# A change to a kernel

A Trainium2 kernel in Tile. Each change is traced through the code before it is run; then its result is given, and at the end why.

## The inputs

From the reference program:

~~~python
D_MODEL = 2048
BATCH = 1
SEQ = 256
DEPTH = 2
CHUNK = 64
Q_BLOCK = 128
D_MIX = D_MODEL
D_POOL = D_MIX // 2
D_DIFF = D_MIX - D_POOL
POOL_WINDOWS = (2, 4, 8, 16)
N_POOL_GROUPS = len(POOL_WINDOWS)
POOL_GROUP_DIM = D_POOL // N_POOL_GROUPS
DIFF_HEADS = 8
DIFF_V_DIM = D_DIFF // DIFF_HEADS
DIFF_QK_DIM = DIFF_V_DIM // 2
D_QK = DIFF_HEADS * 2 * DIFF_QK_DIM
D_IN = 2 * D_POOL + 2 * D_QK + 2 * D_DIFF
ROPE_THETA = 10000.0
EPS = 1e-6
NEG_INF = -1e30
kernel_name = "hybrid_pool_diffattn_sandwich_adaln"
_drawn_inputs = setup_inputs
def setup_inputs(seed: int = 0) -> dict:
    key = jax.random.key(seed)
    ks = jax.random.split(key, 20)
    f32 = jnp.float32
    nrm = lambda k, shape, s: jax.random.normal(k, shape, f32) * s
    x = jax.random.normal(ks[0], (BATCH, SEQ, D_MODEL), f32)
    c = jax.random.normal(ks[1], (BATCH, D_MODEL), f32)
    offset = jax.random.randint(ks[2], (BATCH, 1), 0, 8192, dtype=jnp.int32)
    positions = offset + jnp.arange(SEQ, dtype=jnp.int32)[None, :]
    return {
        "x": x,
        "c": c,
        "positions": positions,
        "w_ada": nrm(ks[3], (DEPTH, D_MODEL, 3 * D_MODEL), 0.1 * D_MODEL ** -0.5),
        "b_ada": nrm(ks[4], (DEPTH, 3 * D_MODEL), 0.01),
        "g_pre": 1.0 + nrm(ks[5], (DEPTH, D_MODEL), 0.02),
        "w_in": nrm(ks[6], (DEPTH, D_MODEL, D_IN), D_MODEL ** -0.5),
        "w_pool": nrm(ks[7], (DEPTH, N_POOL_GROUPS, POOL_GROUP_DIM, POOL_GROUP_DIM), POOL_GROUP_DIM ** -0.5),
        "pool_scale": 1.0 + nrm(ks[8], (DEPTH, D_POOL), 0.02),
        "lambda_q1": nrm(ks[9], (DEPTH, DIFF_QK_DIM), 0.1),
        "lambda_k1": nrm(ks[10], (DEPTH, DIFF_QK_DIM), 0.1),
        "lambda_q2": nrm(ks[11], (DEPTH, DIFF_QK_DIM), 0.1),
        "lambda_k2": nrm(ks[12], (DEPTH, DIFF_QK_DIM), 0.1),
        "subln_g": 1.0 + nrm(ks[13], (DEPTH, DIFF_V_DIM), 0.02),
        "w_out": nrm(ks[14], (DEPTH, D_MIX, D_MODEL), D_MIX ** -0.5),
        "g_post": 1.0 + nrm(ks[15], (DEPTH, D_MODEL), 0.02),
    }
def setup_inputs(seed=0):
    import zlib
    import numpy as np
    out = dict(_drawn_inputs(seed))
    spreads = {}
    factors = {'pool_scale': 3.661, 'lambda_q1': 3.883, 'subln_g': 3.893, 'g_post': 2.684}
    for name, (base, spread) in spreads.items():
        noise = np.random.default_rng([zlib.crc32(name.encode()), seed]).standard_normal(out[name].shape)
        drawn = base * np.exp(spread * noise) if base else spread * noise
        out[name] = __import__('jax').numpy.asarray(drawn.astype(out[name].dtype))
    for name, factor in factors.items():
        out[name] = (out[name] * factor).astype(out[name].dtype)
    return out
~~~

## The kernel

This version passes the check below. Parts that the changes do not touch are left out, as marked.

~~~python
import math
from contextlib import ExitStack
import numpy as np
import concourse.bass as bass
import concourse.tile as tile
from concourse import mybir
from concourse._compat import with_exitstack
F32 = mybir.dt.float32
F32R = mybir.dt.float32r
BF16 = mybir.dt.bfloat16
I32 = mybir.dt.int32
AF = mybir.ActivationFunctionType
ALU = mybir.AluOpType
AX = mybir.AxisListType
PSUM = bass.MemoryType.PSUM
DEPTH = 2
S = 256
D = 2048
P = 128
NST = S // P
KT = D // P
NB = 512
H = 8
DQK = 64
HALF = 32
CHUNK = 64
WINDOWS = (2, 4, 8, 16)
EPS = 1e-6
NEG = -1e30
SCALE = 1.0 / math.sqrt(DQK)
LAM_INIT = [0.8 - 0.6 * math.exp(-0.3 * i) for i in range(DEPTH)]
INV_FREQ = (
# ... lines 33 to 37 left out
U, GP, Q, K, V, GD = (0, 1), (2, 3), (4, 5), (6, 7), (8, 9), (10, 11)
def _pi_parts():
    hi, lo = 2 * math.pi, 2.4492935982947064e-16
    parts, rem = [], hi
    for _ in range(5):
        q = 2.0 ** (math.floor(math.log2(rem)) - 7)
        p = math.floor(rem / q) * q
        parts.append(p)
        rem -= p
    last = parts[:2] + [(hi - parts[0] - parts[1]) + lo]
    return parts, last
class Unit:
    def __init__(self, w, l, nb, k, first, last, more):
        self.w, self.l, self.nb, self.k = w, l, nb, k
        self.first, self.last, self.more = first, last, more
        self.extras = []
        self.group, self.far, self.quiet = 0, False, False
class Watched:
    def __init__(self, clock, key, eng):
        self.clock, self.key, self.eng = clock, key, eng
    def __getattr__(self, name):
        f = getattr(self.eng, name)
        def call(*args, **kw):
            aps = [x for x in args if hasattr(x, "tensor")]
            named = {k: x for k, x in kw.items() if hasattr(x, "tensor")}
            outs = [named.pop(k) for k in ("out", "accum_out") if k in named]
            if "out" not in kw:
                outs.insert(0, aps.pop(0))
            table = [n for f, n in Clock.TABLES for x in args if type(x) is type(f) and x == f]
            self.clock.note(self.key, name, outs, aps + list(named.values()), "accum_out" in kw, table)
            return f(*args, **kw)
        return call
class Clock:
    ENGINES = ("tensor", "vector", "scalar", "gpsimd", "sync")
    COST = {"vector": (0.07, 1.05e-3, 0.01, 0.13), "scalar": (0.085, 0.86e-3, 0.13, 0.15), "gpsimd": (0.25, 2.3e-3, 0.0, 0.15)}
    TABLES = ((AF.Exp, 1), (AF.Silu, 2), (AF.Sin, 3))
    MB_US, LANDING = 0.40, 1.6
    RINGS = {"raw": 4, "ada": 3, "whi": 3, "wlo": 3, "acc": 4}
    def __init__(self, nc):
        self.now = dict.fromkeys(self.ENGINES, 0.0)
        self.wrote, self.used, self.last = {}, {}, 0.0
        self.link, self.table, self.rings = 0.0, 0, {}
        for k in self.ENGINES:
            setattr(self, k, Watched(self, k, getattr(nc, k)))
    @staticmethod
    def region(x):
        step = x.ap[0][0]
        p, f = divmod(x.offset, step) if step else (0, x.offset)
        n = x.tensor.name
        if n.startswith(("acc", "ps")):
            return n, 0, P, 0, 1
        return n, p, p + x.ap[0][1], f, f + 1 + sum(abs(s) * (c - 1) for s, c in x.ap[1:])
    @staticmethod
    def latest(d, x):
        n, p0, p1, f0, f1 = Clock.region(x)
        return max((e[4] for e in d.get(n, ()) if e[0] < p1 and p0 < e[1] and e[2] < f1 and f0 < e[3]), default=0.0)
    @staticmethod
    def mark(d, x, t):
        n, p0, p1, f0, f1 = Clock.region(x)
        d[n] = [e for e in d.get(n, ()) if not (p0 <= e[0] and e[1] <= p1 and f0 <= e[2] and e[3] <= f1 and e[4] <= t)]
        d[n].append((p0, p1, f0, f1, t))
    def tile(self, tag, name):
        if tag in self.RINGS:
            r = self.rings.setdefault(tag, [])
            if len(r) >= self.RINGS[tag]:
                old = r[-self.RINGS[tag]]
                t = max(e[4] for d in (self.used, self.wrote) for e in d.get(old, [(0,) * 5]))
                self.used[name] = [(0, P, 0, 1 << 20, t)]
            r.append(name)
    def note(self, key, op, outs, ins, total, table):
        size = lambda x: math.prod(x.shape[1:])
        outs, ins = ([x for x in xs if not x.tensor.name.startswith(("in_", "out_"))] for xs in (outs, ins))
        t = self.now[key]
        for x in ins:
            t = max(t, self.latest(self.wrote, x))
            if key != "tensor" and x.tensor.name.startswith(("acc", "ps")):
                t = max(t, self.latest(self.used, x))
        for x in outs:
            if key != "tensor" or not self.wrote.get(x.tensor.name):
                t = max(t, self.latest(self.used, x))
        if "dma" in op:
            self.now[key] = t + 0.35
            x = (outs + ins)[0]
            self.link = max(self.link, t + 0.8) + size(x) * x.shape[0] * 4e-6 / self.MB_US
            end, done = t, self.link + self.LANDING
        elif key == "tensor":
            n, dt = size(outs[0]), ins[-1].dtype
            if op == "transpose":
                t += 0.109
            elif dt == F32:
                t += max(0.109, 0.835e-3 * n) * (1 if ins[0].shape[0] == DQK else 2)
            else:
                t += 0.0135 + 0.4167e-3 * n if dt == F32R else 0.08
            end, done = t, t + 0.27
            self.now[key] = t
        else:
            fixed, each, accum, after = self.COST[key]
            if table and table[0] != self.table:
                self.table = table[0]
                t += 1.29
            t += fixed + each * max(size(x) for x in outs + ins) + total * accum
            end, done = t, t + after
            self.now[key] = t
        for x in ins:
            self.mark(self.used, x, end)
        for x in outs:
            self.mark(self.wrote, x, done)
            self.mark(self.used, x, done)
        self.last = max(self.last, done)
class Kern:
    def __init__(self, ctx, tc, a, out):
        self.tc, self.nc, self.a, self.out = tc, Clock(tc.nc), a, out
        pool = lambda name, bufs, **kw: ctx.enter_context(tc.tile_pool(name=name, bufs=bufs, **kw))
        self.cp = pool("cp", 1)
        self.sp = pool("sp", 2)
        self.zp = pool("zp", 12)
        self.hp = pool("hp", 9)
        self.rawp = pool("rawp", 4)
        self.wp = pool("wp", 3)
        self.adap = pool("adap", 3)
        self.tp = pool("tp", 4)
        self.pp = pool("pp", 2)
        self.accp = pool("accp", 4, space=PSUM)
        self.psp = pool("psp", 4, space=PSUM)
        self.dp = pool("dp", 2, space=bass.MemoryType.DRAM)
        self.names = 0
        self.live = 0
    def name(self, s):
        self.names += 1
        return f"{s}{self.names}"
    def t(self, pool, shape, tag, dt=F32, **kw):
        tile = pool.tile(shape, dt, tag=tag, name=self.name(tag), **kw)
        self.nc.tile(tag, tile.tensor.name)
        return tile
    def ps(self):
        self.live += 1
        return self.t(self.psp, [P, 512], "ps")
    def setup(self):
        nc, a, cp = self.nc, self.a, self.cp
        self.cb = self.t(cp, [P, D], "cb")
        nc.sync.dma_start(self.cb[0:1, :], a["c"])
        consts = self.t(cp, [P, HALF + P], "consts")
        nc.scalar.dma_start(consts, a["consts"])
        self.invf, self.ident = consts[:, :HALF], consts[:, HALF:]
        self.pos_i = self.t(cp, [P, NST], "posi", I32)
        nc.sync.dma_start(self.pos_i, a["positions"])
        self.cols = self.t(cp, [P, DEPTH, 89], "cols")
        nc.scalar.dma_start(self.cols, a["cols"])
        self.ones = self.t(cp, [1, P], "ones")
        nc.vector.memset(self.ones, 1.0)
        self.halfpi = self.t(cp, [P, 1], "halfpi")
        nc.vector.memset(self.halfpi, math.pi / 2)
        self.ind = self.t(cp, [P, P], "ind", BF16)
        nc.vector.memset(self.ind, 0.0)
        self.neg = self.t(cp, [P, 2, CHUNK], "neg", BF16)
        nc.vector.memset(self.neg, NEG)
        for m in range(2):
            nc.vector.memset(self.ind[m * DQK : m * DQK + 1, 0:CHUNK], 1.0)
        self.sqj = self.t(cp, [P, NB], "sqj", BF16)
        self.load_x()
        for j in range(4):
            b, c = self.ps(), self.cb[:, j * 512 : (j + 1) * 512]
            nc.tensor.matmul(b, self.ones, c[0:1, :], start=True, stop=True)
            nc.scalar.copy(c, b)
            if j == 2:
                self.xss = self.t(self.sp, [P, NST, 4], "xss")
                self.square(0, 0)
        self.live -= 4
        self.rope_angles()
        for i in range(1, 4):
            self.square(0, i, nc.vector)
        self.b1 = self.t(cp, [P, DEPTH, 32], "b1")
        nc.vector.tensor_scalar(self.b1, self.cols[:, :, 16:48], 1.0, None, op0=ALU.add)
        for l in range(DEPTH):
            sub = self.cols[:, l, 88:89]
            nc.vector.tensor_scalar(sub, sub, 1.0 - LAM_INIT[l], None, op0=ALU.mult)
        self.mod = [self.t(cp, [P, 2, 48], f"mod{l}") for l in range(DEPTH)]
        self.A = [self.t(cp, [P, KT], f"A{l}") for l in range(DEPTH)]
        self.B = [self.t(cp, [P, KT], f"B{l}") for l in range(DEPTH)]
    def load_x(self):
        self.x = [self.t(self.cp, [P, D], f"x{st}") for st in range(NST)]
        for st in range(NST):
            self.nc.sync.dma_start(self.x[st], self.a["x"][st * P : (st + 1) * P, :])
# ... lines 221 to 226 left out
        for _ in range(self.LAG):
# ... lines 228 to 241 left out
    def rope_angles(self):
        nc, cp = self.nc, self.cp
        v = nc.vector
        W = NST * HALF
# ... lines 246 to 260 left out
        terms = [(41000.0 * sh * p, nh, sh * p) for p in parts] + [(sh / 2 * p, nl, p) for p in parts]
        terms.sort(key=lambda z: -z[0])
        for _, n, c in terms:
            v.scalar_tensor_tensor(ang, n, -c, ang, op0=ALU.mult, op1=ALU.add)
        v.tensor_scalar(ni, ang, inv, None, op0=ALU.mult)
        v.tensor_copy(nf, ni)
        for c in last:
            v.scalar_tensor_tensor(ang, nf, -c, ang, op0=ALU.mult, op1=ALU.add)
        v.scalar_tensor_tensor(mag, ang, -1.0, ang, op0=ALU.mult, op1=ALU.max)
        self.mag, self.ang = mag, ang
    def rope_sines(self):
        nc, cp = self.nc, self.cp
        mag, ang = self.mag, self.ang
        self.cos = [self.t(cp, [P, NST, HALF], f"cos{i}") for i in range(2)]
        self.sin = [self.t(cp, [P, NST, 2, HALF], f"sin{i}") for i in range(2)]
        cos, sin = self.cos[1], self.sin[1]
        nc.scalar.activation(cos.rearrange("p s d -> p (s d)"), mag, AF.Sin, bias=self.halfpi, scale=-1.0)
        a3 = ang.rearrange("p (s d) -> p s d", s=NST)
        nc.scalar.activation(sin[:, :, 1, :], a3, AF.Sin)
    def rope_tables(self):
        v, cos, sin = self.nc.vector, self.cos[1], self.sin[1]
        v.tensor_scalar(sin[:, :, 0, :], sin[:, :, 1, :], -1.0, None, op0=ALU.mult)
        v.tensor_scalar(self.cos[0], cos, SCALE, None, op0=ALU.mult)
        v.tensor_scalar(self.sin[0], sin, SCALE, None, op0=ALU.mult)
# ... lines 285 to 303 left out
    def rms(self, parts, tag):
        s1 = self.t(self.sp, [P, 1], tag + "s")
        self.nc.vector.tensor_reduce(s1, parts, axis=AX.X, op=ALU.add)
        yield s1
        yield from self.rsqrt(s1, 1, 1.0 / D, tag)
    def together(self, *gens, lag=0):
        got, left, turn = [None] * len(gens), list(range(len(gens))), 0
        while left:
            for i in list(left):
                if turn >= i * lag:
                    try:
                        got[i] = next(gens[i])
                    except StopIteration:
                        left.remove(i)
            turn += 1
        return got
    def split(self, src, shape, hi_tag, lo_tag, pool):
        parts = [self.t(pool, shape, tag, F32R) for tag in (hi_tag, lo_tag)]
        self.split_into(*parts, src)
        return parts
    def split_into(self, hi, lo, src):
        self.nc.scalar.copy(hi, src)
        self.nc.vector.tensor_tensor(lo, src, hi.bitcast(F32), op=ALU.subtract)
    def ada_load(self, lead=False):
        if self.to_load:
            l, nt, i = self.to_load.pop(0)
            w = self.t(self.zp, [P, D // 2], "z") if lead else self.t(self.adap, [P, D // 2], "ada")
            self.nc.sync.dma_start(w, self.a["w_ada"][l, nt][:, i * D // 2 : (i + 1) * D // 2])
            self.loaded.append(w)
    def ada(self, l, nt, i, load=True):
        w = self.loaded.pop(0)
        self.nc.vector.scalar_tensor_tensor(
            w, w, 1.0, self.cb[:, i * D // 2 : (i + 1) * D // 2], op0=ALU.mult, op1=ALU.mult,
            accum_out=self.mod[l][:, i, nt : nt + 1],
        )
        if load:
            self.ada_load()
        if i and 16 <= nt < 32:
            self.ab(l, nt - 16)
            self.made[l] = nt - 15
            kp = (nt - 16) // 2
            if nt % 2 and l == self.l and kp not in self.begun:
                self.begin(self.begin_h(l, kp), True)
        if i and nt == 47:
            self.begin(self.gate(l), True)
    def ab(self, l, kt):
        v = self.nc.vector
        sl, m = slice(kt, kt + 1), self.mod[l]
        sc = slice(16 + kt, 17 + kt)
        v.scalar_tensor_tensor(self.A[l][:, sl], m[:, 0, sc], m[:, 1, sc], self.b1[:, l, sl], op0=ALU.add, op1=ALU.add)
        v.tensor_tensor(self.A[l][:, sl], self.A[l][:, sl], self.cols[:, l, 48 + kt : 49 + kt], op=ALU.mult)
        v.scalar_tensor_tensor(self.B[l][:, sl], m[:, 0, sl], m[:, 1, sl], self.cols[:, l, sl], op0=ALU.add, op1=ALU.add)
    def gate(self, l):
# ... lines 357 to 362 left out
        b = self.ps()
        nc.tensor.transpose(b[0:KT, 0:P], col, self.ident)
        yield 0
        row = self.t(self.sp, [KT, P], "grow", bufs=1)
        nc.scalar.copy(row, b[0:KT, 0:P])
        self.live -= 1
        far = self.t(self.dp, [1, D], "gate")
        nc.sync.dma_start(far.rearrange("o (k p) -> (o k) p", p=P), row)
        while len(self.cat) < 4 or not self.pooled >= 4:
            yield 0
        self.G = self.t(self.cp, [P, D], "Gw")
        nc.sync.dma_start(self.G, far.partition_broadcast(P))
        self.G_made = True
    def square(self, st, j, eng=None):
        if eng:
            x, junk = self.x[st][:, j * 512 : (j + 1) * 512], self.t(self.tp, [P, NB], "t2")
            eng.scalar_tensor_tensor(junk, x, 1.0, x, op0=ALU.mult, op1=ALU.mult, accum_out=self.xss[:, st, j : j + 1])
            return
        self.nc.scalar.activation(
            self.sqj, self.x[st][:, j * 512 : (j + 1) * 512], AF.Square, accum_out=self.xss[:, st, j : j + 1]
        )
    def pre_norm(self):
        s1 = self.t(self.sp, [P, NST], "xs1")
        self.nc.vector.tensor_reduce(s1, self.xss, axis=AX.X, op=ALU.add)
        (r,) = self.together(self.rsqrt(s1, NST, 1.0 / D, "xr"))
        self.xr = [r[:, st : st + 1] for st in range(NST)]
    def begin_h(self, l, kp, lead=False):
        self.begun.add(kp)
        self.leading += lead
        return self.make_h(l, kp, lead)
    def make_h(self, l, kp, lead=False):
        nc = self.nc
        xn = self.t(self.tp, [P, NST, S], "t2")
# ... lines 396 to 403 left out
        for i in range(2):
            for st in range(NST):
                nc.tensor.transpose(b[:, i * S + st * P : i * S + (st + 1) * P], xn[:, st, i * P : (i + 1) * P], self.ident)
        yield 0
        while self.leading and not lead:
            yield 0
        hf = self.t(self.tp, [P, 2, S], "hf", bufs=2)
        parts = [self.t(self.hp, [P, 2, S], tag, F32R) for tag in ("hhi", "hlo")]
        for i in range(2):
            kt = 2 * kp + i
            while kt >= self.made[l]:
                yield 0
            hi, lo = (p[:, i, :] for p in parts)
# ... lines 417 to 420 left out
            if lead:
                yield 0
                nc.vector.tensor_tensor(lo, hf[:, i, :], hi.bitcast(F32), op=ALU.subtract)
        self.live -= 1
        if lead:
            self.leading -= 1
# ... lines 427 to 429 left out
    def load(self, i):
        if i < len(self.seq):
            u = self.units[self.seq[i]]
            u.raw = self.t(self.rawp, [P, 2, NB], "raw")
            self.nc.sync.dma_start(u.raw, self.a[u.w][u.l, u.nb][:, u.k : u.k + 2, :])
    def mm(self, u, acc, sts=range(NST)):
        nc = self.nc
        hi, lo = u.parts
        kw = {"skip_group_check": True} if u.more else {}
        lh, ll = (self.h if u.w == "w_in" else self.cat)[u.k // 2]
        for i in range(2):
            order = [(st, p) for st in sts for p in ((lh, hi), (lh, lo), (ll, hi))]
            if u is self.units[0]:
                order = [(st, p) for p in ((lh, hi), (ll, hi), (lh, lo)) for st in sts]
            f = u.first and i == 0 and not u.more
            e = u.last and i == 1
            if u.w == "w_in" and u.nb in GP:
                self.mm_turned(u, acc, lh[:, i, :], ll[:, i, :], i, sts, f, e)
                continue
            seen = {st: 0 for st in sts}
            for st, (a, b) in order:
                seen[st] += 1
                nc.tensor.matmul(
                    acc[st], a[:, i, st * P : (st + 1) * P], b[:, i, :], start=f and seen[st] == 1, stop=e and seen[st] == 3, **kw
                )
    def mm_turned(self, u, acc, lh, ll, i, sts, f, e):
        hi, lo = (p[:, i, :] for p in u.parts)
        rows = slice(sts[0] * P, (sts[-1] + 1) * P)
        for n, (a, b) in enumerate(((lh, hi), (ll, hi), (lh, lo))):
            for ct in range(4):
                self.nc.tensor.matmul(
                    acc[ct // 2][:, ct % 2 * S + rows.start : ct % 2 * S + rows.stop], b[:, ct * P : (ct + 1) * P], a[:, rows],
                    start=f and n == 0 and ct % 2 == 0 and sts[0] == 0, stop=e and n == 2, skip_group_check=True,
                )
    def accs(self):
        return [self.t(self.accp, [P, NB], "acc") for _ in range(NST)]
    DEEP, RAW, ADA = 2, 4, 4
    BANKS = 4
    TODO = 1
    SLACK, AHEAD = 1.0, 0.5
    SHARE = True
    LATE, LAG = 10, 6
    QUIET = 7
    EARLY = (11.0, 8.0, 2.5, 2.5)
    START = [1, 2]
    RATE = {(0, 2): 0.82, (1, 2): 0.85, (0, 0): 0.92, (0, 1): 0.9, (1, 0): 0.8, (1, 1): 0.35}
    ORDERS = [[6, 0, 4, 8, 11, 5, 1, 7, 2, 10, 3, 9], [5, 2, 4, 7, 0, 3, 6, 1, 10, 11, 8, 9]]
    def plan(self):
        extras = []
        for l in range(DEPTH):
            for kt in range(KT):
                extras += [(l, nt, i) for nt in (kt, 16 + kt) for i in range(2)]
            extras += [(l, 32 + nt, i) for nt in range(KT) for i in range(2)]
        self.to_load = list(extras)
        units = []
        lead = []
        credit = 0.0
        kp_at = [[None] * 8 for _ in range(DEPTH)]
        def take(to):
            e = extras.pop(0)
            to.append(e)
            if e[2] and 16 <= e[1] < 32 and e[1] % 2:
                kp_at[e[0]][(e[1] - 16) // 2] = len(units) + 3
        while kp_at[0][self.START[0] - 1] is None:
            take(lead)
        for i in range(8):
            if kp_at[0][i]:
                kp_at[0][i] = 0
        for l in range(DEPTH):
            done, ended, first = [0] * 12, [], len(units)
            if l:
                kp_at[l] = [None if t is None else 0 for t in kp_at[l]]
            while len(ended) < 12:
                for b in range(12):
                    if done[b] == 8:
                        continue
                    av = sum(1 for t in kp_at[l] if t is not None and t <= len(units))
                    if av <= done[b]:
                        while kp_at[l][done[b]] is None:
                            take(units[-1].extras)
                        av = done[b] + 1
                    for kp in range(done[b], av):
                        u = Unit("w_in", l, b, 2 * kp, kp == done[b], kp == av - 1, done[b] > 0)
                        u.end = av == 8
                        units.append(u)
                        credit = min(credit + self.RATE[l, 2 if extras and extras[0][1] >= 32 else 0], 2)
                        u.quiet = l > 0 and len(units) <= first + 4
                        while credit >= 1 and extras and not u.quiet:
                            take(u.extras)
                            credit -= 1
# ... lines 520 to 527 left out
            for nb, k0, k1 in out:
                if nb == 2 and k0:
                    while extras and extras[0][0] == l:
                        take(units[-2].extras)
                for kp in range(k0, k1):
                    last = kp == k1 - 1 and (k1 == 8 or nb < 2)
                    u = Unit("w_out", l, nb, 2 * kp, kp == 0 or kp == k0 and nb < 2, last, nb < 2 and k0 > 0)
                    u.end = kp == 7
                    units.append(u)
                    credit = min(credit + self.RATE[l, 1], 2)
                    if k0 and nb == 1:
                        u.group, u.far = 2 * l + 1, True
                    u.quiet = k0 == 4 and 4 * (2, 3, 0, 1).index(nb) + kp - 4 >= 12 - self.QUIET
                    while credit >= 1 and extras and not u.quiet:
                        take(u.extras)
                        credit -= 1
            while l + 1 < DEPTH and kp_at[l + 1][self.START[l + 1] - 1] is None:
                take(units[-9].extras)
        for i, u in enumerate(units):
            u.when = i - self.DEEP
        for l in range(1, DEPTH):
            i = next(i for i, u in enumerate(units) if u.l == l)
            for u in units[i : i + 4]:
                u.group = 2 * l
            units[i + 3].far = True
            units[i].when, units[i + 1].when, units[i + 2].when = i - 5, i - 4, i - 3
            units[i + 4].when = units[i + 5].when = i + 3.5
        for i, u in enumerate(units):
            if u.far and u.w == "w_out" and not units[i - 1].far:
                for v, ahead in zip(units[i : i + 4], self.EARLY):
                    v.when = i - ahead
        self.seq = sorted(range(len(units)), key=lambda i: (units[i].when, i))
        return lead, units
    def run(self):
        lead, self.units = self.plan()
        self.loaded, self.side, self.due, self.todo = [], [], {}, []
        self.made, self.leading = [0] * DEPTH, 0
        self.at, self.needs, self.pairs, self.turning, self.pools = 0, {}, 0, False, False
        self.setup()
        self.begin_layer(0)
        for i in range(len(lead)):
            if i == len(lead) - 1:
                self.load(0)
            self.ada_load(True)
        for i in range(1, self.RAW):
            self.load(i)
            if i <= self.ADA:
                self.ada_load()
        for i, e in enumerate(lead):
            if i == 1:
                for j in range(4):
                    self.square(1, j)
                self.rope_sines()
            if i == 2:
                self.pre_norm()
            if i == 5:
                for kp in range(self.START[0]):
                    self.begin(self.begin_h(0, kp, True))
            if i == len(lead) - 1:
                self.advance(slack=99)
                self.begin_split(self.units[0])
                self.cut = 0
                self.end_split(self.units[0])
            self.ada(*e, load=False)
            self.advance(slack=99)
            if i == 5:
                self.rope_tables()
        while self.side:
            self.advance(slack=99)
        self.split_to(-1)
        for l in range(DEPTH):
            self.layer(l)
    def split_to(self, t):
        while self.cut < len(self.seq) and self.units[self.seq[self.cut]].when <= t:
            u = self.units[self.seq[self.cut]]
            self.begin_split(u)
            self.end_split(u)
    def begin_split(self, u):
        where = [(self.zp, "z")] * 2 if u.far else [(self.wp, "whi"), (self.wp, "wlo")]
        u.parts = [self.t(pool, [P, 2, NB], tag, F32R) for pool, tag in where]
        self.nc.scalar.copy(u.parts[0], u.raw)
    def end_split(self, u):
        self.nc.vector.tensor_tensor(u.parts[1], u.raw, u.parts[0].bitcast(F32), op=ALU.subtract)
        self.load(self.cut + self.RAW)
        self.cut += 1
    def advance(self, force=False, slack=None):
        slack = self.SLACK if slack is None else slack
        moved = False
        for g in list(self.side):
            while g in self.needs and self.fits(g) and self.due[g] <= self.nc.now["tensor"] + slack:
                moved |= self.step(g)
                if self.needs.get(g, 0) >= 0:
                    break
        if force and not moved:
            for g in sorted(self.side, key=lambda g: self.due.get(g, 0)):
                if self.fits(g) and self.step(g):
                    return
            if self.todo:
                self.ada(*self.todo.pop(0))
    def begin(self, g, first=False):
        self.due[g] = max(self.nc.now["scalar"], self.nc.now["vector"])
        self.side.insert(0 if first else len(self.side), g)
        self.step(g)
    def fits(self, g):
        return self.live + abs(self.needs[g]) <= self.BANKS
    def step(self, g):
        self.nc.last = 0.0
        try:
            self.needs[g] = next(g)
            self.due[g] = max(self.nc.last, self.due.get(g, 0))
        except StopIteration:
            self.needs.pop(g, None)
            self.side.remove(g)
        return self.nc.last > 0
    def drain(self, cond):
        while not cond():
            self.advance(True)
    def slot(self):
        i = self.at
        u = self.units[i]
        self.start(i)
        nxt = self.units[i + 1] if i + 1 < len(self.units) else None
        if nxt and u.last and nxt.first and nxt.w == u.w and nxt.l == u.l and nxt.more:
            self.preload(i + 1)
        self.mm(u, self.acc[u.w, u.nb])
        self.at += 1
        self.over(u)
    def start(self, i):
        u = self.units[i]
        self.split_to(i)
        if self.after:
            self.after.pop(0)()
        if u.first and (u.w, u.nb) not in self.acc:
            self.preload(i)
    def over(self, u):
        if u.last:
            self.after.append(lambda: (self.end_visit if u.w == "w_in" else self.end_out)(u))
    def group(self):
        us = [u for u in self.units[self.at :] if u.group == self.units[self.at].group]
        for u in us:
            self.start(self.at)
            self.mm(u, self.acc[u.w, u.nb], [0])
            self.at += 1
        yield
        for u in us:
            self.mm(u, self.acc[u.w, u.nb], [1])
        yield us
    def beside(self, u):
        self.advance()
        self.todo += u.extras
        while self.todo and (self.nc.now["vector"] <= self.nc.now["tensor"] + self.AHEAD or len(self.todo) > self.TODO):
            self.ada(*self.todo.pop(0))
    def preload(self, i):
        u = self.units[i]
        self.acc[u.w, u.nb] = acc = self.accs()
        if u.more:
            z = self.z if u.w == "w_in" else self.y
            for st in range(NST):
                if st and u.last and self.SHARE:
                    self.nc.vector.tensor_copy(acc[st], z[u.nb][:, st, :])
                else:
                    self.nc.scalar.copy(acc[st], z[u.nb][:, st, :])
    def begin_layer(self, l):
        self.l = l
        self.h, self.begun = {}, set()
        self.wps = self.t(self.cp, [P, 8, S], "Gw")
        self.done, self.turned, self.pooled = set(), set(), 0
        self.z, self.y, self.acc, self.after = {}, {}, {}, []
        self.cat = {}
        self.G_made = False
        self.n = 0
    def layer(self, l):
        while self.units[self.at].w == "w_in":
            u = self.units[self.at]
            self.drain(lambda: u.k // 2 in self.h)
            self.slot()
            self.beside(u)
            self.n += 1
            if self.n == self.LATE and l == 0:
                self.begin(self.late_setup())
            if self.n == self.LATE + 8:
                self.begin(self.load_pool_weights(l))
        while self.after:
            self.after.pop(0)()
        self.tail(l)
    def end_visit(self, u):
        nc, nb = self.nc, u.nb
        acc = self.acc.pop(("w_in", nb))
        if u.k // 2 == 0 or nb not in self.z:
            self.z[nb] = self.t(self.zp, [P, NST, NB], "z")
        z = self.z[nb]
# ... lines 719 to 726 left out
    def load_pool_weights(self, l):
        for g in range(4):
            self.nc.sync.dma_start(self.wps[:, 2 * g : 2 * g + 2, :], self.a["w_pool"][l][:, 2 * g : 2 * g + 2, :])
            yield 0
    def finished(self, l, nb):
        for b in range(2):
            if nb in (U[b], GP[b]) and {U[b], GP[b]} <= self.done:
                for g in range(2 * b, 2 * b + 2):
                    self.begin(self.pool_group(l, g))
            if nb in (Q[b], K[b], V[b], GD[b]) and {Q[b], K[b], V[b], GD[b]} <= self.done:
                for hp in range(2 * b, 2 * b + 2):
                    self.begin(self.heads(l, hp))
    def rope(self, nb, acc):
        nc, v = self.nc, self.nc.vector
        z = self.z[nb]
        self.drain(lambda: not self.turning)
        self.turning = True
        cos, sin = (x[0 if nb in Q else 1] for x in (self.cos, self.sin))
        def turn():
# ... lines 746 to 757 left out
            for st in range(NST):
                yield 1
                b = self.ps()
                for h in range(4):
                    nc.tensor.transpose(b[:, h * P : (h + 1) * P], rot[st][:, h * P : (h + 1) * P], self.ident)
                yield 0
                nc.scalar.copy(z[:, st, :], b)
                self.live -= 1
            self.turning = False
            self.turned.add(nb)
        self.begin(turn(), True)
    def heads(self, l, hp):
        nc, v = self.nc, self.nc.vector
        blk, h0 = hp // 2, 2 * (hp % 2)
        qT, kT, vz, gz = (self.z[i[blk]] for i in (Q, K, V, GD))
        sm = lambda tag, n, dt=F32: self.t(self.sp, [P, n], tag, dt)
        nm, s, rs = sm("nm", 8), sm("s", 8), sm("rs", 8)
        while self.pairs >= 2 or not {Q[blk], K[blk]} <= self.turned:
            yield 0
        self.pairs += 1
        p, bank = [], {}
        for h in range(2):
# ... lines 780 to 784 left out
            for t, o in ((0, slice(0, P)), (1, slice(P, 3 * P))):
                for m, r in maps:
                    nc.tensor.matmul(
                        bank[h, m][:, o], qT[r, t, c], kT[r, 0 : t + 1, c], start=t == 0, stop=False, skip_group_check=True
                    )
            for m, r in maps:
                o = bank[h, m].rearrange("p (t k) -> p t k", t=2)[:, :, CHUNK:P]
                nc.tensor.matmul(o, self.ind[r, :], self.neg[r, :, :], start=False, stop=True, skip_group_check=True)
            yield 0
            p0 = self.t(self.tp, [P, 2, P], "t1")
            p1 = self.t(self.tp, [P, 2, S], "t2")
            p.append((p0, p1))
            for m in range(2):
                b = bank[h, m]
                parts = ((0, b[:, 0:P]), (1, b[:, P : 3 * P]))
                e = [slice(4 * h + 2 * t + m, 4 * h + 2 * t + m + 1) for t in range(2)]
                for t, o in parts:
                    v.tensor_reduce(nm[:, e[t]], o, axis=AX.X, op=ALU.max, negate=True)
                for t, o in parts:
                    nc.scalar.activation(p[h][t][:, m, :], o, AF.Exp, bias=nm[:, e[t]], accum_out=s[:, e[t]])
                self.live -= 1
        v.reciprocal(rs, s)
        s2 = s.rearrange("p (j m) -> p j m", m=2)
        r2 = rs.rearrange("p (j m) -> p j m", m=2)
        co = sm("co", 4)
        v.scalar_tensor_tensor(co, s2[:, :, 0], self.nlam[:, l : l + 1], r2[:, :, 1], op0=ALU.mult, op1=ALU.mult)
        for h in range(2):
            for t in range(2):
                q = p[h][t]
                a = co[:, 2 * h + t : 2 * h + t + 1]
                v.scalar_tensor_tensor(q[:, 0, :], q[:, 1, :], a, q[:, 0, :], op0=ALU.mult, op1=ALU.add)
        yield 2
        bt = [self.ps() for _ in range(2)]
        for h in range(2):
            for t in range(2):
                for j in range(t + 1):
                    nc.tensor.transpose(bt[h][:, (t + j) * P : (t + j + 1) * P], p[h][t][:, 0, j * P : (j + 1) * P], self.ident)
        self.pairs -= 1
        yield 0
        av = self.ps()
        for h in range(2):
            aT = self.t(self.pp, [P, 3, P], "aT")
            nc.scalar.copy(aT.rearrange("p i q -> p (i q)"), bt[h][:, 0 : 3 * P])
            self.live -= 1
            hs = slice((h0 + h) * P, (h0 + h + 1) * P)
            o = av[:, 2 * h * P : (2 * h + 1) * P]
            nc.tensor.matmul(o, aT[:, 0, :], vz[:, 0, hs], start=True, stop=True)
            o = av[:, (2 * h + 1) * P : (2 * h + 2) * P]
            nc.tensor.matmul(o, aT[:, 1, :], vz[:, 0, hs], start=True, stop=False)
            nc.tensor.matmul(o, aT[:, 2, :], vz[:, 1, hs], start=False, stop=True)
        yield 0
        ss = sm("ass", 4)
        for i in range(4):
            nc.scalar.activation(
                self.sqj[:, i * P : (i + 1) * P], av[:, i * P : (i + 1) * P], AF.Square, scale=rs[:, 2 * i : 2 * i + 1],
                accum_out=ss[:, i : i + 1],
            )
        yield 0
        (f,) = self.together(self.rsqrt(ss, 4, 1.0 / P, "ar", r2[:, :, 0]))
        for i in range(4):
            h, t = i // 2, i % 2
            g = gz[:, t, (h0 + h) * P : (h0 + h + 1) * P]
            v.scalar_tensor_tensor(g, av[:, i * P : (i + 1) * P], f[:, i : i + 1], g, op0=ALU.mult, op1=ALU.mult)
        self.live -= 1
        yield from self.make_cat(gz, h0, 4 + hp, self.cols[:, l, 88:89])
    def make_cat(self, z, c0, kp, scale):
        nc = self.nc
        yield 1
        b = self.ps()
        for i in range(2):
            for st in range(NST):
                nc.tensor.transpose(
                    b[:, i * S + st * P : i * S + (st + 1) * P], z[:, st, (c0 + i) * P : (c0 + i + 1) * P], self.ident
                )
        yield 0
        self.live -= 1
        hi, lo = (self.t(self.hp, [P, 2, S], tag, F32R) for tag in ("hhi", "hlo"))
        b = b.rearrange("p (i s) -> p i s", i=2)
        nc.scalar.activation(hi, b, AF.Copy, scale=scale)
        nc.vector.scalar_tensor_tensor(lo, b, scale, hi.bitcast(F32), op0=ALU.mult, op1=ALU.subtract)
        self.cat[kp] = hi, lo
    def pool_group(self, l, g):
        nc = self.nc
        half, gg = g // 2, g % 2
        u, gp = self.z[U[half]], self.z[GP[half]]
        yield 1
        b = self.ps()
        for ct in range(2):
            c = slice((2 * gg + ct) * P, (2 * gg + ct + 1) * P)
            o = b[:, ct * S : (ct + 1) * S]
            bd = self.band[:, g, :]
            nc.tensor.matmul(o[:, 0 : P + 16], u[:, 0, c], bd[:, 0 : P + 16], start=True, stop=False, skip_group_check=True)
            nc.tensor.matmul(o[:, P:S], u[:, 1, c], bd[:, P + 16 :], start=False, stop=True, skip_group_check=True)
        yield 0
        while self.pools:
            yield 0
        self.pools = True
        pt = self.t(self.tp, [P, 2, S], "hf", bufs=2)
        nc.scalar.copy(pt.rearrange("p c s -> p (c s)"), b)
        self.live -= 1
        yield 1
        m = self.ps()
        for dt in range(2):
            for ct in range(2):
                nc.tensor.matmul(
                    m[:, dt * S : (dt + 1) * S], self.wps[:, 2 * g + ct, dt * P : (dt + 1) * P], pt[:, ct, :],
                    start=ct == 0, stop=ct == 1,
                )
        self.pools = False
        self.pooled += 1
        yield 0
        for dt in range(2):
            zz = gp[:, gg, dt * S : (dt + 1) * S]
            nc.vector.scalar_tensor_tensor(
                zz, m[:, dt * S : (dt + 1) * S], self.cols[:, l, 80 + 2 * g + dt : 81 + 2 * g + dt], zz, op0=ALU.mult, op1=ALU.mult
            )
        self.live -= 1
        hi, lo = parts = [self.t(self.hp, [P, 2, S], tag, F32R) for tag in ("hhi", "hlo")]
        self.split_into(hi, lo, gp[:, gg, :].rearrange("p (d s) -> p d s", d=2))
        self.cat[g] = parts
    def end_out(self, u):
        acc = self.acc.pop(("w_out", u.nb))
        self.y[u.nb] = self.t(self.zp, [P, NST, NB], "z")
        for st in range(NST):
            if u.end:
                self.end_y(u.nb, acc, st)
            else:
                self.nc.scalar.copy(self.y[u.nb][:, st, :], acc[st])
    def end_y(self, nb, acc, st):
        nc = self.nc
        nc.scalar.activation(self.sqj, acc[st], AF.Square, accum_out=self.yss[:, st, nb : nb + 1])
        nc.vector.tensor_tensor(self.y[nb][:, st, :], acc[st], self.G[:, nb * NB : (nb + 1) * NB], op=ALU.mult)
    def residual(self, l, st, y, r, blocks):
        nc = self.nc
        for nb in blocks:
            c = slice(nb * NB, (nb + 1) * NB)
            nc.vector.scalar_tensor_tensor(self.x[st][:, c], y[nb][:, st, :], r, self.x[st][:, c], op0=ALU.mult, op1=ALU.add)
            if l == DEPTH - 1:
                nc.sync.dma_start(self.out[st * P : (st + 1) * P, c], self.x[st][:, c])
    def half_h(self, l, st):
# ... lines 925 to 929 left out
        for kp in self.lead:
            b[kp] = self.ps()
            for i in range(2):
                nc.tensor.transpose(b[kp][:, i * P : (i + 1) * P], xn[kp][:, i * P : (i + 1) * P], self.ident)
        yield
        for kp in self.lead:
            hf = self.t(self.tp, [P, 2, P], "t1")
            for i in range(2):
# ... lines 938 to 941 left out
                )
            self.live -= 1
            hi, lo = (p[:, :, st * P : (st + 1) * P] for p in self.h[kp])
            nc.scalar.copy(hi, hf)
            yield
            v.tensor_tensor(lo, hf, hi.bitcast(F32), op=ALU.subtract)
    def tail(self, l):
        self.yss = self.t(self.sp, [P, NST, 4], "yss")
        while not self.units[self.at].group:
            u = self.units[self.at]
            self.drain(lambda: u.k // 2 in self.cat)
            if u.end:
                self.drain(lambda: self.G_made)
            self.slot()
            self.beside(u)
        self.turn_over(l)
    def turn_over(self, l):
        more = l + 1 < DEPTH
        nc, y, nb, yss = self.nc, self.y, self.units[self.at].nb, self.yss
        g = self.group()
        next(g)
# ... lines 963 to 970 left out
        if not more:
            self.end_y(nb, acc, 1)
            (r,) = self.together(self.rms(yss[:, 1, :], "yb"))
            self.residual(l, 1, y, r, order)
            return
        for j in order[:2]:
            self.square(0, j)
# ... lines 978 to 982 left out
        l += 1
        us = [u for u in self.units[self.at :] if u.group == 2 * l]
        self.begin_split(us[-1])
        self.lead = sorted({u.k // 2 for u in us})
# ... lines 987 to 999 left out
        for _ in half:
# ... lines 1001 to 1004 left out
        for _ in self.half_h(l, 1):
# ... lines 1006 to 1012 left out
        self.after.pop(0)()
        self.split_to(self.at - 0.5)
        for u in us:
            self.beside(u)
        self.n += len(us)
@with_exitstack
def tile_trunk(ctx: ExitStack, tc: tile.TileContext, a, out):
    ctx.enter_context(tc.manual_schedule())
    Kern(ctx, tc, a, out).run()
def _constants():
    s = np.arange(S)
    band = np.zeros((4, S, S), np.float32)
    for g, w in enumerate(WINDOWS):
        d = s[None, :] - s[:, None]
        cnt = np.minimum(s + 1, w).astype(np.float32)
        band[g] = np.where((d >= 0) & (d < w), np.float32(1) / cnt[None, :], np.float32(0)) - np.eye(S, dtype=np.float32)
    blocks = np.concatenate([band[:, :P, : P + 16], band[:, P:, P:]], axis=2)
    return {
        "consts": np.concatenate([np.broadcast_to(np.array(INV_FREQ, np.float32), (P, HALF)), np.eye(P, dtype=np.float32)], axis=1),
        "band": blocks.transpose(1, 0, 2),
    }
def kernel(**inputs):
# ... lines 1035 to 1050 left out
    host = {k: np.ascontiguousarray(v) for k, v in host.items()}
    nc = bacc.Bacc("TRN2", target_bir_lowering=False, num_devices=1)
    arrays, args = {}, {}
    for k, v in host.items():
        arrays[f"in_{k}"] = v
        args[k] = nc.dram_tensor(f"in_{k}", v.shape, mybir.dt.from_np(v.dtype), kind="ExternalInput").ap()
    out = nc.dram_tensor("out_0", (S, D), F32, kind="ExternalOutput").ap()
    with tile.TileContext(nc) as tc:
        tile_trunk(tc, args, out)
    r = run_bass_kernel_spmd(nc, [arrays], core_ids=[0])
    return np.asarray(r.results[0]["out_0"]).reshape(1, S, D)
~~~

## The check

Each version is built for the chip and then run in the instruction-level simulator with its race detector on. The run must end, and the outputs must be finite and agree with the reference within bounds. A version can fail by a data race, a semaphore race, a deadlock, NaN or inf, wrong values, a read of memory that it has not written, or a refusal by the build. The simulator fills memory that was never written with NaN and refuses most reads of bytes that still belong to an earlier tile. Tile gives a tile its slot at its first write; tiles of one tag take their slots in the order in which the code first writes them, while other ready work may be reordered; a deadlock over slots is found when the kernel is built.

## Change 1, to the kernel above

~~~diff
--- before.py
+++ after.py
@@ -72,11 +72,12 @@
     COST = {"vector": (0.07, 1.05e-3, 0.01, 0.13), "scalar": (0.085, 0.86e-3, 0.13, 0.15), "gpsimd": (0.25, 2.3e-3, 0.0, 0.15)}
     TABLES = ((AF.Exp, 1), (AF.Silu, 2), (AF.Sin, 3))
     MB_US, LANDING = 0.40, 1.6
+    COLD = (2.0, 3.4)
     RINGS = {"raw": 4, "ada": 3, "whi": 3, "wlo": 3, "acc": 4}
     def __init__(self, nc):
         self.now = dict.fromkeys(self.ENGINES, 0.0)
         self.wrote, self.used, self.last = {}, {}, 0.0
-        self.link, self.table, self.rings = 0.0, 0, {}
+        self.link, self.table, self.rings, self.cold = 0.0, 0, {}, 0.0
         for k in self.ENGINES:
             setattr(self, k, Watched(self, k, getattr(nc, k)))
     @staticmethod
@@ -107,7 +108,7 @@
     def note(self, key, op, outs, ins, total, table):
         size = lambda x: math.prod(x.shape[1:])
         outs, ins = ([x for x in xs if not x.tensor.name.startswith(("in_", "out_"))] for xs in (outs, ins))
-        t = self.now[key]
+        t = was = self.now[key]
         for x in ins:
             t = max(t, self.latest(self.wrote, x))
             if key != "tensor" and x.tensor.name.startswith(("acc", "ps")):
@@ -121,13 +122,16 @@
             self.link = max(self.link, t + 0.8) + size(x) * x.shape[0] * 4e-6 / self.MB_US
             end, done = t, self.link + self.LANDING
         elif key == "tensor":
-            n, dt = size(outs[0]), ins[-1].dtype
+            n, dt, began = size(outs[0]), ins[-1].dtype, t
             if op == "transpose":
                 t += 0.109
             elif dt == F32:
                 t += max(0.109, 0.835e-3 * n) * (1 if ins[0].shape[0] == DQK else 2)
             else:
                 t += 0.0135 + 0.4167e-3 * n if dt == F32R else 0.08
+            if began - was > self.COLD[0]:
+                self.cold = began + self.COLD[1]
+            t = max(t, min(self.cold, 2 * t - began))
             end, done = t, t + 0.27
             self.now[key] = t
         else:
@@ -465,7 +469,7 @@
         return [self.t(self.accp, [P, NB], "acc") for _ in range(NST)]
     DEEP, RAW, ADA = 2, 4, 4
     BANKS = 4
-    TODO = 1
+    TODO = (1, 1)
     SLACK, AHEAD = 1.0, 0.5
     SHARE = True
     LATE, LAG = 10, 6
@@ -562,7 +566,7 @@
         lead, self.units = self.plan()
         self.loaded, self.side, self.due, self.todo = [], [], {}, []
         self.made, self.leading = [0] * DEPTH, 0
-        self.at, self.needs, self.pairs, self.turning, self.pools = 0, {}, 0, False, False
+        self.at, self.needs, self.pairs, self.turning, self.pools, self.turned_a = 0, {}, 0, False, False, False
         self.setup()
         self.begin_layer(0)
         for i in range(len(lead)):
@@ -675,8 +679,12 @@
     def beside(self, u):
         self.advance()
         self.todo += u.extras
-        while self.todo and (self.nc.now["vector"] <= self.nc.now["tensor"] + self.AHEAD or len(self.todo) > self.TODO):
+        while self.todo and (self.nc.now["vector"] <= self.nc.now["tensor"] + self.AHEAD or len(self.todo) > self.put_off()):
             self.ada(*self.todo.pop(0))
+    def put_off(self):
+        l, nt, _ = self.todo[0]
+        left = sum(u.l == self.l for u in self.units[self.at :])
+        return min(self.TODO[l == self.l and nt < 32], left - 5)
     def preload(self, i):
         u = self.units[i]
         self.acc[u.w, u.nb] = acc = self.accs()
@@ -821,17 +829,23 @@
                     nc.tensor.transpose(bt[h][:, (t + j) * P : (t + j + 1) * P], p[h][t][:, 0, j * P : (j + 1) * P], self.ident)
         self.pairs -= 1
         yield 0
+        while self.turned_a:
+            yield 0
+        self.turned_a = True
+        aT = [self.t(self.pp, [P, 3, P], "aT") for _ in range(2)]
+        for h in range(2):
+            nc.scalar.copy(aT[h].rearrange("p i q -> p (i q)"), bt[h][:, 0 : 3 * P])
+        self.live -= 2
+        yield 1
+        self.turned_a = False
         av = self.ps()
         for h in range(2):
-            aT = self.t(self.pp, [P, 3, P], "aT")
-            nc.scalar.copy(aT.rearrange("p i q -> p (i q)"), bt[h][:, 0 : 3 * P])
-            self.live -= 1
             hs = slice((h0 + h) * P, (h0 + h + 1) * P)
             o = av[:, 2 * h * P : (2 * h + 1) * P]
-            nc.tensor.matmul(o, aT[:, 0, :], vz[:, 0, hs], start=True, stop=True)
+            nc.tensor.matmul(o, aT[h][:, 0, :], vz[:, 0, hs], start=True, stop=True)
             o = av[:, (2 * h + 1) * P : (2 * h + 2) * P]
-            nc.tensor.matmul(o, aT[:, 1, :], vz[:, 0, hs], start=True, stop=False)
-            nc.tensor.matmul(o, aT[:, 2, :], vz[:, 1, hs], start=False, stop=True)
+            nc.tensor.matmul(o, aT[h][:, 1, :], vz[:, 0, hs], start=True, stop=False)
+            nc.tensor.matmul(o, aT[h][:, 2, :], vz[:, 1, hs], start=False, stop=True)
         yield 0
         ss = sm("ass", 4)
         for i in range(4):
~~~

### Trace

1. The hunks, in order.
- `COLD`, `self.cold`, `was`, `began`: the Python clock model adds a cold penalty on tensor time. No buffer is touched, but emission order shifts through `due`, `advance` and `beside`.
- `TODO = (1, 1)` and `put_off()`: the backlog limit of `self.todo` in `beside`. This touches the order of `ada` calls (pool tag "ada", `mod[l]`).
- `self.turned_a`: a new flag in `run`.
- `heads`: both "aT" tiles (pool `pp`, bufs 2, [128,3,128] fp32) are copied from `bt[0]` and `bt[1]` first. Then come `self.live -= 2` and `yield 1`, and only after that `av = self.ps()` (tag "ps", bufs 4) and the matmuls.

2. Clock arithmetic. `t = max(t, min(self.cold, 2 * t - began))` uses floats only.
- With `cold` = 0, `min` gives 0 and t stands.
- After a stall over 2.0 with began = 10, `cold` = 13.4. A transpose gives t = 10.109, and min(13.4, 10.218) sets t = 10.218.
- `began` is bound in the tensor branch, where it is used. `self.cold` is set in `__init__`.
- Instructions and operands are the same; only their trace order moves. Tile derives its semaphores from the traced accesses.

3. Can `put_off` index an empty list or loop for ever? The condition starts `while self.todo and (...)`, so `self.todo[0]` exists whenever `put_off` is called.
- `self.TODO[bool]` indexes a tuple and gives 1 either way.
- With left = 40 the limit is min(1, 35) = 1, as before. With left = 6 it is 1, with left = 5 it is 0, and with left = 2 it is −3.
- At a limit of 0 or below, every entry is popped, and the loop ends on the empty list.
- The effect is that `ada` calls come at most one entry earlier near the end of a layer.

4. Does an earlier `ada` find its weight tile? `w = self.loaded.pop(0)` is followed by `if load: self.ada_load()`, so pops and loads stay in step.
- `to_load` and `todo` share the FIFO order of `extras`.
- `run` preloads three tiles: i = 1, 2, 3 of `range(1, self.RAW)`, matching `adap` bufs 3. Each new load comes after the read of the tile it replaces.
- `ada` can re-enter the scheduler only through `self.begin(...)`, which steps one generator once. The pairing of weight tile to `(l, nt, i)` is kept.

5. Does an earlier `ada` for layer l+1 write something still in use? It writes `mod[l+1]`, `A[l+1]` and `B[l+1]`, which are per-layer tags.
- `begin_h` needs `l == self.l`, which is false for next-layer entries while layer l runs.
- An entry flushed before `begin_layer` therefore does not start `make_h` for its kp. Such starts lie in the left-out lines of `turn_over`; they are not printed and are not guessed at.
- In `plan`, `kp_at[l] = [None if t is None else 0 ...]` treats entries already handed to earlier units as available at once. A full flush agrees with that assumption, and `self.made[l]` is set either way.

6. Are the "aT" bytes written before they are read? The transposes fill `bt[h]` at `(t + j) * P`: (0,0) gives 0, (1,0) gives 128 and (1,1) gives 256, so columns 0:384 are written.
- The copy reads `bt[h][:, 0 : 3 * P]` into all 384 columns of `aT[h]`. ScalarE reading PSUM and writing fp32 to SBUF is legal.
- The matmuls read `aT[h][:, 0..2, :]` with the same h that forms `hs`.
- For h = 1, `av` columns 256:384 and 384:512 are written.

7. Can the "aT" slots deadlock? The pool has two slots, and pair A holds both from its copies until its matmuls.
- A second pair B would need them for its own copies. B spins on `while self.turned_a: yield 0`.
- A clears the flag on resume: `self.turned_a = False`. From there through `av = self.ps()` and all six matmuls there is no `yield` and no call into the scheduler.
- So B's copies are traced after A's matmuls, and the slots are released by instructions earlier in program order. The flag closes this.

8. Can the Python scheduler stall, with A waiting on a bank that B holds? Take `live` by hand.
- A and B each hold their `bt` pair: live = 4. A copies, so live = 2. `yield 1` then tests `fits`: 2 + 1 ≤ 4, which is true.
- Could others fill the last two banks first? A third pair C could take score banks; its `yield` values are in the left-out lines 780 to 784. It frees each bank with `self.live -= 1` after its Exp, one `yield 0` later, and that yield needs only live ≤ 4.
- `make_cat`, `turn` and `gate` also release after a `yield 0`. The `make_h` allocation lines are left out, and its wait on `self.made[l]` is served by `ada` calls.
- `pool_group` holds `b` while spinning on `self.pools`, and the owner of that flag needs 1 bank. If B holds 2 and a pool spinner holds 1, live = 3 and 3 + 1 ≤ 4 still admits A or the owner.
- A full 4 needs two pool spinners plus B, or B plus another spinning pair. In the second case `self.pairs -= 1` lets C reach `yield 2`, and with B at 2, C fits: live = 4 with both spinning, and A starves.
- That needs three pairs past their transposes within one gap. `advance` walks `side` in start order, and A is older than B and C, but A is gated by `due`. It would also need both head blocks active together. This case is possible but narrow.

9. PSUM slots. The old code took `av` before freeing the `bt` banks and without a `fits` test, so `live` could pass 4 for a moment. Now `av` is taken after `self.live -= 2` and a test.
- A slot is given at first write, and the first write of `av` is traced after both copies that release `bt`.
- At most 4 "ps" tiles are open in trace order. This is tighter than before.

10. `start` flags in `av`. The Trainium skill, "PSUM — Partial Sum Buffer", states that a first matmul clears the written bits of the whole bank but not the data.
- The order is: cols 0:128 start and stop; cols 128:256 start, then accumulate; then 256:384; then 384:512 start, then accumulate.
- Each group finishes before the next start, and matmuls complete in program order as that page states. No partial sum loses its bits.

11. Neighbours. The two copies now sit back to back on ScalarE, with different banks and different destinations. No wait was hand-written, so none was removed. SBUF space is the same: two slots of 1536 bytes per partition.

12. Weighing. No fault is certain.
- The numerics and operands are unchanged.
- The remaining risks are schedule-dependent: the starvation case of step 8, or a slot cycle in another tag from the shifted order. Either would show as a hang or a build deadlock.
- The riskiest new access is B's copy into an "aT" slot that A's matmuls have not yet read. `while self.turned_a: yield 0` closes it, together with the yield-free stretch after the flag is cleared.
- The version is expected to pass, with deadlock as the next most likely outcome.

Verdict before the run: it passes the check (chance of passing: 77 in 100).

### Result

The version passed the check.

## Why change 1 passed

A near version deadlocked:

~~~text
DeadlockException: Deadlock detected!
Tile aT1502_7203 (needed by I-7205, InstTensorCopy from kernel.py::68) is waiting for a slot of tag 'aT' of pool 'pp' (bufs=2); all of that tag's slots are held by aT1492_7161, aT1493_7162.
Tile ps1506_7217 (needed by I-7219, InstMatmult from kernel.py::68) is waiting for a slot of tag 'ps' of pool 'psp' (bufs=4); all of that tag's slots are held by ps1494_7165, ps1495_7166, ps1496_7173, ps1497_7174.
Tile raw1510_7229 (needed by I-7230, InstDMACopy from kernel.py::68) is waiting for a slot of tag 'raw' of pool 'rawp' (bufs=4); all of that tag's slots are held by raw1480_7098, raw1483_7116, raw1491_7147, raw1501_7189.
[cut]
~~~

From that version to this one:

~~~diff
--- before.py
+++ after.py
@@ -470,5 +470,5 @@
     DEEP, RAW, ADA = 2, 4, 4
     BANKS = 4
-    TODO = (8, 1)
+    TODO = (1, 1)
     SLACK, AHEAD = 1.0, 0.5
     SHARE = True
@@ -567,5 +567,5 @@
         self.loaded, self.side, self.due, self.todo = [], [], {}, []
         self.made, self.leading = [0] * DEPTH, 0
-        self.at, self.needs, self.pairs, self.turning, self.pools = 0, {}, 0, False, False
+        self.at, self.needs, self.pairs, self.turning, self.pools, self.turned_a = 0, {}, 0, False, False, False
         self.setup()
         self.begin_layer(0)
@@ -684,5 +684,6 @@
     def put_off(self):
         l, nt, _ = self.todo[0]
-        return self.TODO[l == self.l and nt < 32]
+        left = sum(u.l == self.l for u in self.units[self.at :])
+        return min(self.TODO[l == self.l and nt < 32], left - 5)
     def preload(self, i):
         u = self.units[i]
@@ -829,4 +830,7 @@
         self.pairs -= 1
         yield 0
+        while self.turned_a:
+            yield 0
+        self.turned_a = True
         aT = [self.t(self.pp, [P, 3, P], "aT") for _ in range(2)]
         for h in range(2):
@@ -834,4 +838,5 @@
         self.live -= 2
         yield 1
+        self.turned_a = False
         av = self.ps()
         for h in range(2):
~~~

The weak place is the new gap in `heads` between the two copies into `aT` and the matmuls that read them. `yield 1` lets another `heads` generator run there, and pool `pp` has two slots, both held by the first pair.

`while self.turned_a: yield 0` keeps a second pair from writing its copies in that gap. From `self.turned_a = False` to the last of the six matmuls no `yield` stands, so both slots are freed by instructions traced earlier.

The near version lacks this flag, and its message shows the cycle. Tile aT1502_7203 waits for an 'aT' slot held by aT1492_7161 and aT1493_7162, and ps1506_7217 waits for a 'ps' slot with all four held. The first pair's matmuls have not run, or its `aT` slots would be free, so they stand at or behind I-7219, which waits for ps1506_7217; whether that tile is their `av` the message does not say. The second pair's `bt` banks are among the four, since they are freed only once its copies run. Its `self.live -= 2` had counted them free already. The 'raw' wait is likely downstream.

The rule comes from the check's text and the message: a tile gets its slot at its first write, so that write must not be traced ahead of the reads that free the slot where those reads, or under `tc.manual_schedule()` work ahead of them on their engine, wait for it. The old code needed no flag, since each copy and its matmuls shared one stretch without a `yield`. The flag alone, without the other edits, is not run.

On a chip. No chip run of this version is shown, and a pass in the simulator leaves that open.

The trace in hindsight. Step 7 decided it: it named the two `aT` slots, the stretch without a `yield`, and the flag, which the near version lacks.

Step 8 is false as worded at "A full 4 needs two pool spinners plus B, or B plus another spinning pair". `rope` takes a bank and then reaches `yield 0`, and `pool_group` holds `b` at its spin, so B at 2 with one of each also gives 4; the `rope` bank is freed on its next step, so that 4 does not last. Its "`advance` walks `side` in start order" does not hold for every generator, since `begin(..., True)` inserts at the front.

The pass settles that starvation does not occur in this build's order. Steps 5 and 8 rested partly on left-out lines of `turn_over`, `heads` and `make_h`, and said so; step 9's count of at most 4 open "ps" tiles rested on left-out lines too, without saying so.

To carry over. When a change puts a `yield` between the first write of pooled tiles and the reads that free them, count how many tiles of that tag the generators can hold or request in the gap against `bufs`. Find the line that keeps a second generator out until those reads are traced.
